# First RMS norm reads its gain from PSUM, with a reworked PE warm-up, a split start-up transpose, and a short matmul trial in the last down projection

A Trainium2 kernel in Tile, reviewed for correctness before it was run.

## The reference

~~~python
import jax, jax.numpy as jnp
from jax import lax
import numpy as np
D_MODEL = 1024
BATCH = 1
SEQ = 512
DEPTH = 1
CHUNK = 64
LEFT_CHUNKS = 8
BAND = (LEFT_CHUNKS + 1) * CHUNK
N_HEADS = 8
HEAD_DIM = 64
D_ATTN = N_HEADS * HEAD_DIM
REL_CLIP = 128
D_CONV = 512
CONV_WIDTH = 31
N_BRANCH = 2
D_IN = 3 * D_ATTN + 2 * D_CONV + N_BRANCH * D_MODEL
D_FF = 2816
EPS = 1e-6
kernel_name = "hybrid_chunked_attn_conformer_conv_macaron"
def rms_norm(x, g):
    xf = x.astype(jnp.float32)
    y = xf * lax.rsqrt(jnp.mean(xf * xf, axis=-1, keepdims=True) + EPS)
    return (y * g.astype(jnp.float32)).astype(x.dtype)
def layer_norm(x, g, b):
    xf = x.astype(jnp.float32)
    mu = jnp.mean(xf, axis=-1, keepdims=True)
    var = jnp.mean(jnp.square(xf - mu), axis=-1, keepdims=True)
    y = (xf - mu) * lax.rsqrt(var + EPS)
    return (y * g.astype(jnp.float32) + b.astype(jnp.float32)).astype(x.dtype)
def swiglu(x, w_gate, w_up, w_down):
    return (jax.nn.silu(x @ w_gate) * (x @ w_up)) @ w_down
def chunked_attention(q, k, v, rel_table):
    B, S, H, Dh = q.shape
    nc = S // CHUNK
    qc = q.reshape(B, nc, CHUNK, H, Dh)
    pad = ((0, 0), (LEFT_CHUNKS, 0), (0, 0), (0, 0), (0, 0))
    kp = jnp.pad(k.reshape(B, nc, CHUNK, H, Dh), pad)
    vp = jnp.pad(v.reshape(B, nc, CHUNK, H, Dh), pad)
    k_band = jnp.concatenate([kp[:, j:j + nc] for j in range(LEFT_CHUNKS + 1)], axis=2)
    v_band = jnp.concatenate([vp[:, j:j + nc] for j in range(LEFT_CHUNKS + 1)], axis=2)
    scores = jnp.einsum('bnqhd,bnkhd->bnhqk', qc, k_band).astype(jnp.float32) * (HEAD_DIM ** -0.5)
    qi = jnp.arange(CHUNK)[:, None]
    kj = jnp.arange(BAND)[None, :]
    dist = qi + LEFT_CHUNKS * CHUNK - kj
    idx = jnp.clip(dist, -REL_CLIP, REL_CLIP) + REL_CLIP
    bias = rel_table.astype(jnp.float32)[:, idx]
    scores = scores + bias[None, None]
    key_chunk = jnp.arange(nc)[:, None] + (jnp.arange(BAND) // CHUNK)[None, :] - LEFT_CHUNKS
    valid = (key_chunk >= 0)[None, :, None, None, :]
    scores = jnp.where(valid, scores, jnp.float32(-1e30))
    p = jax.nn.softmax(scores, axis=-1).astype(v.dtype)
    out = jnp.einsum('bnhqk,bnkhd->bnqhd', p, v_band)
    return out.reshape(B, S, H * Dh)
def conv_module(c_in, glu_bias, dw_w, dw_b, ln_g, ln_b, w_out):
    c = c_in + glu_bias
    c = c[..., :D_CONV] * jax.nn.sigmoid(c[..., D_CONV:])
    c = lax.conv_general_dilated(
        c, dw_w.astype(c.dtype), window_strides=(1,), padding=((CONV_WIDTH - 1, 0),),
        dimension_numbers=('NWC', 'WIO', 'NWC'), feature_group_count=D_CONV) + dw_b
    c = jax.nn.silu(layer_norm(c, ln_g, ln_b))
    return c @ w_out
def hybrid_mixer(u, w_in, gate_bias, rel_table, w_attn_out, conv_glu_bias, conv_dw_w,
                 conv_dw_b, conv_ln_g, conv_ln_b, conv_w_out, w_out):
    B, S, _ = u.shape
    proj = u @ w_in
    q, k, v, c_in, g = jnp.split(
        proj, [D_ATTN, 2 * D_ATTN, 3 * D_ATTN, 3 * D_ATTN + 2 * D_CONV], axis=-1)
    shp = (B, S, N_HEADS, HEAD_DIM)
    y_a = chunked_attention(q.reshape(shp), k.reshape(shp), v.reshape(shp), rel_table) @ w_attn_out
    y_b = conv_module(c_in, conv_glu_bias, conv_dw_w, conv_dw_b, conv_ln_g, conv_ln_b, conv_w_out)
    gates = jax.nn.sigmoid(g + gate_bias)
    merged = gates[..., :D_MODEL] * y_a + gates[..., D_MODEL:] * y_b
    return merged @ w_out
def setup_inputs(seed: int = 0) -> dict:
    key = jax.random.key(seed)
    ks = jax.random.split(key, 32)
    L, D = DEPTH, D_MODEL
    def w(k, shape, fan_in):
        return jax.random.normal(k, shape, jnp.float32) * (fan_in ** -0.5)
    def gain(k, shape):
        return 1.0 + 0.05 * jax.random.normal(k, shape, jnp.float32)
    def small(k, shape, s=0.02):
        return s * jax.random.normal(k, shape, jnp.float32)
    return {
        "x": jax.random.normal(ks[0], (BATCH, SEQ, D), jnp.float32),
        "ffn1_norm_pre": gain(ks[1], (L, D)),
        "ffn1_w_gate": w(ks[2], (L, D, D_FF), D),
        "ffn1_w_up": w(ks[3], (L, D, D_FF), D),
        "ffn1_w_down": w(ks[4], (L, D_FF, D), D_FF),
        "ffn1_norm_post": gain(ks[5], (L, D)),
        "mix_norm_pre": gain(ks[6], (L, D)),
        "w_in": w(ks[7], (L, D, D_IN), D),
        "gate_bias": small(ks[8], (L, N_BRANCH * D), 0.1),
        "rel_table": small(ks[9], (L, N_HEADS, 2 * REL_CLIP + 1), 0.5),
        "w_attn_out": w(ks[10], (L, D_ATTN, D), D_ATTN),
        "conv_glu_bias": small(ks[11], (L, 2 * D_CONV)),
        "conv_dw_w": w(ks[12], (L, CONV_WIDTH, 1, D_CONV), CONV_WIDTH),
        "conv_dw_b": small(ks[13], (L, D_CONV)),
        "conv_ln_g": gain(ks[14], (L, D_CONV)),
        "conv_ln_b": small(ks[15], (L, D_CONV)),
        "conv_w_out": w(ks[16], (L, D_CONV, D), D_CONV),
        "w_out": w(ks[17], (L, D, D), D),
        "mix_norm_post": gain(ks[18], (L, D)),
        "ffn2_norm_pre": gain(ks[19], (L, D)),
        "ffn2_w_gate": w(ks[20], (L, D, D_FF), D),
        "ffn2_w_up": w(ks[21], (L, D, D_FF), D),
        "ffn2_w_down": w(ks[22], (L, D_FF, D), D_FF),
        "ffn2_norm_post": gain(ks[23], (L, D)),
    }
def reference(x, ffn1_norm_pre, ffn1_w_gate, ffn1_w_up, ffn1_w_down, ffn1_norm_post,
              mix_norm_pre, w_in, gate_bias, rel_table, w_attn_out, conv_glu_bias,
              conv_dw_w, conv_dw_b, conv_ln_g, conv_ln_b, conv_w_out, w_out, mix_norm_post,
              ffn2_norm_pre, ffn2_w_gate, ffn2_w_up, ffn2_w_down, ffn2_norm_post):
    h = x
    for l in range(DEPTH):
        f = swiglu(rms_norm(h, ffn1_norm_pre[l]), ffn1_w_gate[l], ffn1_w_up[l], ffn1_w_down[l])
        h = h + 0.5 * rms_norm(f, ffn1_norm_post[l])
        m = hybrid_mixer(rms_norm(h, mix_norm_pre[l]), w_in[l], gate_bias[l], rel_table[l],
                         w_attn_out[l], conv_glu_bias[l], conv_dw_w[l], conv_dw_b[l],
                         conv_ln_g[l], conv_ln_b[l], conv_w_out[l], w_out[l])
        h = h + rms_norm(m, mix_norm_post[l])
        f = swiglu(rms_norm(h, ffn2_norm_pre[l]), ffn2_w_gate[l], ffn2_w_up[l], ffn2_w_down[l])
        h = h + 0.5 * rms_norm(f, ffn2_norm_post[l])
    return h
_drawn_inputs = setup_inputs
def setup_inputs(seed=0):
    import zlib
    import numpy as np
    out = dict(_drawn_inputs(seed))
    spreads = {}
    factors = {'conv_glu_bias': 3.653, 'conv_ln_b': 4.016, 'ffn2_norm_post': 3.676}
    for name, (base, spread) in spreads.items():
        noise = np.random.default_rng([zlib.crc32(name.encode()), seed]).standard_normal(out[name].shape)
        drawn = base * np.exp(spread * noise) if base else spread * noise
        out[name] = __import__('jax').numpy.asarray(drawn.astype(out[name].dtype))
    for name, factor in factors.items():
        out[name] = (out[name] * factor).astype(out[name].dtype)
    return out
~~~

## The kernel before

This version passed the check below.

~~~python
from contextlib import ExitStack
import concourse.bass as bass
import concourse.tile as tile
from concourse import mybir
from concourse.masks import make_identity
from concourse._compat import with_exitstack
F32 = mybir.dt.float32
F32R = mybir.dt.float32r
BF16 = mybir.dt.bfloat16
AF = mybir.ActivationFunctionType
ALU = mybir.AluOpType
P = 128
S = 512
D = 1024
NT = S // P
KD = D // P
FF = 2816
NF = FF // P
H = 8
DH = 64
DC = 512
NC = DC // P
CW = 31
CLIP = 128
TAB = 2 * CLIP + 1
TABP = 640
EPS = 1e-6
C_GATE = 0
C_GLU = C_GATE + 16
C_DWW = C_GLU + 8
C_DWB = C_DWW + NC * CW
C_LNG = C_DWB + NC
C_LNB = C_LNG + NC
C_ALL = C_LNB + NC
TAIL = 5
AHEAD = 3
HALF = S // 2
CONV_MAIN = 90
CONV_STEP = 8
GATE_ORDER = [(i, j) for j in range(6) for i in range(2)]
@with_exitstack
def kernel_body(
    ctx: ExitStack,
    tc: tile.TileContext,
    x: bass.AP,
    gains: bass.AP,
    chan: bass.AP,
    rel: bass.AP,
    w1: bass.AP,
    wm: bass.AP,
    w2: bass.AP,
    out: bass.AP,
):
    nc = tc.nc
    ctx.enter_context(tc.manual_schedule(engines={mybir.EngineType.Pool}))
    ALLP = slice(None)
    const = ctx.enter_context(tc.tile_pool(name="const", bufs=1))
    gpool = ctx.enter_context(tc.tile_pool(name="gpool", bufs=2))
    raws = ctx.enter_context(tc.tile_pool(name="raws", bufs=3))
    ring = ctx.enter_context(tc.tile_pool(name="ring", bufs=6))
    upool = ctx.enter_context(tc.tile_pool(name="upool", bufs=1))
    tmps = ctx.enter_context(tc.tile_pool(name="tmps", bufs=3))
    stat = ctx.enter_context(tc.tile_pool(name="stat", bufs=8))
    psum = ctx.enter_context(tc.tile_pool(name="psum", bufs=8, space=bass.MemoryType.PSUM))
    dram = ctx.enter_context(tc.tile_pool(name="dram", bufs=1, space=bass.MemoryType.DRAM))
    def bank():
        return psum.tile([P, 512], F32, name="ps")
    def two_banks():
        return [bank(), bank()]
    def wide():
        return tmps.tile([P, D], F32, name="xn")
    def split(hi, lo, src):
        nc.scalar.copy(out=hi, in_=src)
        nc.vector.tensor_tensor(out=lo, in0=src, in1=hi.bitcast(F32), op=ALU.subtract)
    blocks = [w[i] for w in (w1, wm, w2) for i in range(w.shape[0])]
    ready = []
    def prefetch(n):
        while blocks and len(ready) < n:
            raw = raws.tile([P, 1024], F32, name="raw")
            nc.sync.dma_start(out=raw, in_=blocks.pop(0))
            pair = (ring.tile([P, 1024], F32R, name="whi"), ring.tile([P, 1024], F32R, name="wlo"))
            split(pair[0], pair[1], raw)
            ready.append(pair)
    def weight(ahead=AHEAD):
        prefetch(ahead + 1)
        return ready.pop(0)
    def in_order():
        return tc.manual_schedule(engines={mybir.EngineType.PE, mybir.EngineType.DVE, mybir.EngineType.Activation})
    def part(pair, *idx):
        return pair[0][idx], pair[1][idx]
    def mm3(ps, a, b, start, stop):
        nc.tensor.matmul(ps, a[0], b[0], start=start, stop=False)
        nc.tensor.matmul(ps, a[0], b[1], start=False, stop=False)
        nc.tensor.matmul(ps, a[1], b[0], start=False, stop=stop)
    def gain(i):
        g = gpool.tile([P, D], F32, name="gain")
        nc.scalar.dma_start(out=g, in_=gains[i, :].partition_broadcast(P))
        return g
    def sums_of_squares(src, junk, scale):
        src = src if isinstance(src, list) else [src]
        n = D // len(src)
        sums = []
        for i, v in enumerate(src):
            sums.append(stat.tile([P, 1], F32, name="ss"))
            nc.scalar.activation(out=junk[:, i * n:(i + 1) * n], in_=v, func=AF.Square, scale=(scale / D) ** 0.5,
                                 accum_out=sums[i])
        return sums
    def rstd_from(sums, scale):
        ms = stat.tile([P, 1], F32, name="ms")
        if len(sums) > 1:
            nc.vector.scalar_tensor_tensor(ms, sums[0], scale * EPS, sums[1], op0=ALU.add, op1=ALU.add)
        else:
            nc.gpsimd.tensor_scalar(ms, sums[0], scale * EPS, None, op0=ALU.add)
        r = stat.tile([P, 1], F32, name="rstd")
        nc.gpsimd.tensor_tensor(r, ms, mhalf, op=ALU.pow)
        return r
    def norm(t, g, n=1):
        xn = wide()
        parts = [slice(i * D // n, (i + 1) * D // n) for i in range(n)]
        r = rstd_from(sums_of_squares([h[:, t, sl] for sl in parts], xn, 1.0), 1.0)
        for sl in parts:
            nc.vector.scalar_tensor_tensor(xn[:, sl], h[:, t, sl], r, g[:, sl], op0=ALU.mult, op1=ALU.mult)
        return xn
    def turn(t, xn, u):
        ts = slice(t * P, (t + 1) * P)
        pss = two_banks()
        for k in range(KD):
            nc.tensor.transpose(pss[k // 4][:, (k % 4) * P:(k % 4 + 1) * P], xn[:, k * P:(k + 1) * P], ident)
        for b, ps in enumerate(pss):
            ks = slice(4 * b, 4 * b + 4)
            split(u[0][:, ks, ts], u[1][:, ks, ts], ps.rearrange("p (k c) -> p k c", c=P))
    def add_normed(t, y, g, scale):
        tmp = wide()
        r = rstd_from(sums_of_squares(y, tmp, scale), scale)
        for i, v in enumerate(y):
            sl = slice(i * 512, (i + 1) * 512)
            nc.vector.scalar_tensor_tensor(tmp[:, sl], v, r, g[:, sl], op0=ALU.mult, op1=ALU.mult)
            nc.vector.tensor_tensor(out=h[:, t, sl], in0=h[:, t, sl], in1=tmp[:, sl], op=ALU.add)
    def new_u():
        return (upool.tile([P, KD, S], F32R, name="uh"), upool.tile([P, KD, S], F32R, name="ul"))
    def columns(w, u, ps, lo=0, hi=S, ks=range(KD), by_part=False):
        if by_part:
            for i, (wi, ui) in enumerate(((0, 0), (1, 0), (0, 1))):
                for k in ks:
                    nc.tensor.matmul(ps[:, lo:hi], w[wi][:, k * P:(k + 1) * P], u[ui][:, k, lo:hi],
                                     start=i == 0 and k == 0, stop=i == 2 and k == KD - 1)
            return
        for k in ks:
            mm3(ps[:, lo:hi], part(w, ALLP, slice(k * P, (k + 1) * P)),
                part(u, ALLP, k, slice(lo, hi)), k == 0, k == KD - 1)
    def rows(w, act, k, acc, t, start, stop, cols=(0, 1)):
        a = part(act, ALLP, k, slice(t * P, (t + 1) * P))
        for i, (ai, bi) in enumerate(((0, 0), (0, 1), (1, 0))):
            for n in cols:
                nc.tensor.matmul(acc[n], a[ai], w[bi][:, n * 512:(n + 1) * 512],
                                 start=start and i == 0, stop=stop and i == 2)
    def row_product(n, act, post, pre=None, turned=None):
        accs = [two_banks() for _ in range(NT)]
        for k in range(n - TAIL):
            w = weight()
            for t in range(NT):
                rows(w, act, k, accs[t], t, k == 0, False)
        ws = [weight(0) for _ in range(TAIL)]
        prefetch(2)
        def run(t, ks, cols=(0, 1)):
            for k in ks:
                rows(ws[k - n + TAIL], act, k, accs[t], t, k == 0, k == n - 1, cols)
        tail = range(n - TAIL, n)
        with in_order():
            for t in range(NT):
                if t < 2 or not turned:
                    if t == NT - 1:
                        for c in range(2):
                            run(t, tail, (c,))
                    else:
                        run(t, tail)
                else:
                    run(t, tail[:TAIL // 2])
                    turned(t - 2)
                    run(t, tail[TAIL // 2:])
                    pre(t - 1)
                    if t == NT - 1:
                        prefetch(3)
                post(t, accs[t])
                if t == 0 and pre:
                    pre(0)
    ident = const.tile([P, P], F32, name="ident")
    make_identity(nc, ident)
    h = const.tile([P, NT, D], F32, name="h")
    mhalf = const.tile([P, 1], F32, name="mhalf")
    nc.vector.memset(mhalf, -0.5)
    first = stat.tile([P, 1], F32, name="first")
    nc.scalar.activation(out=first, in_=mhalf, func=AF.Silu)
    def load_x(t):
        nc.sync.dma_start(out=h[:, t, :], in_=x[t * P:(t + 1) * P, :])
    row = wide()
    nc.scalar.dma_start(out=row[0:1, :], in_=gains[0:1, :])
    load_x(0)
    load_x(1)
    g_pre = gpool.tile([P, D], F32, name="gain")
    with tc.tile_pool(name="warm", bufs=1) as wp, tc.manual_schedule(engines={mybir.EngineType.PE}):
        ones = wp.tile([P, P], F32, name="ones")
        nc.vector.memset(ones, 1.0)
        wr = wp.tile([P, 512], F32R, name="wr")
        nc.vector.memset(wr.bitcast(F32), 1.0)
        wb = wp.tile([P, 512], BF16, name="wb")
        nc.vector.memset(wb, 1.0)
        warm = bank()
        for _ in range(6):
            nc.tensor.matmul(warm, wr[:, 0:P], wr, start=True, stop=True)
        for b, ps in enumerate(two_banks()):
            sl = slice(b * 512, (b + 1) * 512)
            nc.tensor.matmul(ps, ones[0:1, :], row[0:1, sl], start=True, stop=True)
            nc.scalar.copy(out=g_pre[:, sl], in_=ps)
        for i in range(4):
            nc.tensor.matmul(warm, wr[:, i * P:(i + 1) * P], wr, start=True, stop=True)
        for i in range(8):
            c0 = max(i - 4, 0) * P
            nc.tensor.matmul(warm, wb[:, c0:c0 + P], wb, start=True, stop=True)
    ch = const.tile([P, C_ALL], F32, name="ch")
    tab_d = dram.tile([H, TABP], F32, name="tab_d")
    def ffn(u, steps, post, pre=None, turned=None, between=None):
        with tc.tile_pool(name="ffn_h", bufs=1) as hp:
            ht = (hp.tile([P, NF, S], F32R, name="hth"), hp.tile([P, NF, S], F32R, name="htl"))
            def hidden(j, ps):
                sh = wide()
                nc.scalar.activation(out=sh[:, 0:S], in_=ps[0], func=AF.Silu)
                nc.vector.tensor_tensor(out=sh[:, S:], in0=sh[:, 0:S], in1=ps[1], op=ALU.mult)
                split(ht[0][:, j, :], ht[1][:, j, :], sh[:, S:])
            ws = []
            head = len(steps)
            pss = [two_banks() for _ in range(head // 2)]
            with in_order():
                for lo in (0, HALF):
                    for i in range(head):
                        if lo == 0:
                            for step in steps[i]:
                                step()
                            ws.append(weight(0))
                        columns(ws[i], u, pss[i // 2][i % 2], lo, lo + HALF, by_part=lo == 0)
            for j, ps in enumerate(pss):
                hidden(j, ps)
            if between:
                between()
            for j in range(head // 2, NF):
                ps = two_banks()
                for i in range(2):
                    columns(weight(), u, ps[i])
                hidden(j, ps)
            row_product(NF, ht, post, pre, turned)
    xns = {}
    u1 = new_u()
    def pre1(t):
        xns[t] = norm(t, g_pre)
    def turned0(t):
        turn(t, xns[t], u1)
    with in_order():
        pre1(0)
        pre1(1)
        prefetch(1)
        load_x(2)
        turned0(0)
        turned0(1)
        prefetch(2)
        load_x(3)
        pre1(2)
    umix = []
    later = {}
    def constants():
        later["post"] = gain(1)
        later["mix"] = gain(2)
        nc.scalar.dma_start(out=ch, in_=chan)
        tab = wide()
        nc.scalar.dma_start(out=tab[0:H, 0:TAB], in_=rel)
        nc.vector.tensor_scalar(tab[0:H, 0:TAB], tab[0:H, 0:TAB], -1.0, None, op0=ALU.mult)
        nc.vector.tensor_copy(out=tab[0:H, TAB:TABP], in_=tab[0:H, TAB - 1:TAB].broadcast_to([H, TABP - TAB]))
        nc.scalar.dma_start(out=tab_d, in_=tab[0:H, 0:TABP])
    def post1(t, y):
        add_normed(t, y, later["post"], 4.0)
    def pre_mix(t):
        xns[t] = norm(t, later["mix"], 2)
    def turned1(t):
        if not umix:
            umix.append(new_u())
        turn(t, xns[t], umix[0])
    def do(f, *args):
        return lambda: f(*args)
    ffn(u1, [[], [do(prefetch, 2), do(pre1, 3)], [do(prefetch, 2), do(turned0, 2)], [do(prefetch, 2), do(turned0, 3)]],
        post1, pre_mix, turned1, constants)
    um = umix[0]
    with tc.tile_pool(name="mix", bufs=1) as mix:
        att = (mix.tile([P, NC, S], F32R, name="atth"), mix.tile([P, NC, S], F32R, name="attl"))
        acc = mix.tile([P, NC, S], F32, name="acc")
        cs = {}
        sgs = {}
        pools = {}
        def conv(j):
            for w in range(CW):
                wc = ch[:, C_DWW + j * CW + w:C_DWW + j * CW + w + 1]
                if w == 0:
                    nc.vector.tensor_scalar(acc[:, j, :], cs[j][:, 0:S], wc, ch[:, C_DWB + j:C_DWB + j + 1],
                                            op0=ALU.mult, op1=ALU.add)
                else:
                    nc.vector.scalar_tensor_tensor(acc[:, j, :], cs[j][:, w:w + S], wc, acc[:, j, :],
                                                   op0=ALU.mult, op1=ALU.add)
                yield
        def room_for_gates(j):
            if j < 3:
                return wide()
            if j < 5:
                return gpool.tile([P, D], F32, name="gain")
            if j == 5:
                return mix.tile([P, D], F32, name="sg")
            if j == 6:
                return pools["mixb"].tile([P, D], F32, name="sg6")
            pools["acc"] = mix.tile([P, 2 * D], F32, name="acc")
            return pools["acc"][:, 0:D]
        def gate(i, j, ps):
            if i == 0:
                sgs[j] = room_for_gates(j)
            c0 = C_GATE + 8 * i + j
            nc.scalar.activation(out=sgs[j][:, i * S:(i + 1) * S], in_=ps, func=AF.Identity,
                                 bias=ch[:, c0:c0 + 1])
        def centred():
            cn = []
            for t in range(NT):
                tp = bank()
                for j in range(NC):
                    nc.tensor.transpose(tp[:, j * P:(j + 1) * P], acc[:, j, t * P:(t + 1) * P], ident)
                st = stat.tile([P, 6], F32, name="bst")
                nc.vector.bn_stats(st, tp)
                mv = stat.tile([P, 2], F32, name="bmv")
                nc.vector.bn_aggr(mv, st)
                va = stat.tile([P, 1], F32, name="ms")
                nc.gpsimd.tensor_scalar(va, mv[:, 1:2], EPS, None, op0=ALU.add)
                r = stat.tile([P, 1], F32, name="rstd")
                nc.gpsimd.tensor_tensor(r, va, mhalf, op=ALU.pow)
                cn.append((tp, mv, r))
            for t, (tp, mv, r) in enumerate(cn):
                cn[t] = mix.tile([P, CW - 1 + S], F32, name="c", bufs=NC)
                nc.vector.tensor_scalar(cn[t][:, 0:S], tp, mv[:, 0:1], r, op0=ALU.subtract, op1=ALU.mult)
            return cn
        with tc.tile_pool(name="attn", bufs=1) as ap, tc.tile_pool(name="attn2", bufs=2) as ap2:
            vs = ap.tile([P, NT, H, 2 * DH], F32R, name="vs")
            def glu(j, ps):
                c = cs[j] = mix.tile([P, CW - 1 + S], F32, name="c", bufs=NC)
                nc.vector.memset(c[:, 0:CW - 1], 0.0)
                sb = wide()[:, 0:S]
                c0 = C_GLU + j
                nc.scalar.activation(out=sb, in_=ps[1], func=AF.Sigmoid, bias=ch[:, c0 + NC:c0 + NC + 1])
                nc.vector.scalar_tensor_tensor(c[:, CW - 1:], ps[0], ch[:, c0:c0 + 1], sb,
                                               op0=ALU.add, op1=ALU.mult)
            def values(t, ps):
                for k in range(KD):
                    mm3(ps, part(um, ALLP, k, slice(t * P, (t + 1) * P)),
                        part(wv[k // 2], ALLP, slice((k % 2) * 512, (k % 2 + 1) * 512)), k == 0, k == KD - 1)
                split(vs[:, t, :, 0:DH], vs[:, t, :, DH:], ps.rearrange("p (h d) -> p h d", h=H))
            mix_steps = [[do(prefetch, 5), do(pre_mix, 3)], [], [], [do(turned1, 2), do(prefetch,3)], [], [do(turned1, 3)]]
            with in_order():
                pcs = [two_banks() for _ in range(3)]
                wc = []
                for i in range(6):
                    for step in mix_steps[i]:
                        step()
                    wc.append(weight(0))
                    columns(wc[i], um, pcs[i // 2][i % 2], 0, HALF, by_part=True)
                for i in range(6):
                    columns(wc[i], um, pcs[i // 2][i % 2], HALF, S)
                    prefetch(min(i + 1, 3))
                    if i % 2:
                        glu(i // 2, pcs[i // 2])
            wv = [weight(0) for _ in range(4)]
            for t in range(NT):
                values(t, bank())
            def queries_keys(ps):
                kls = [ap.tile([P, S], F32R, name=f"kl{e}") for e in range(2)]
                qs = [ap.tile([P, S], F32R, name=f"q{e}") for e in range(2)]
                khs = [ap.tile([P, S], F32R, name=f"k{e}") for e in range(2)]
                own = (slice(0, DH), slice(DH, P))
                for rs, q, kh in zip(own, qs, khs):
                    nc.scalar.mul(out=q[rs, :], in_=ps[0][rs, :], mul=-(DH ** -0.5))
                    nc.scalar.copy(out=kh[rs, :], in_=ps[1][rs, :])
                for rs, ro, q, kh, kl in zip(own, own[::-1], qs, khs, kls):
                    nc.vector.scalar_tensor_tensor(q[ro, :], ps[0][rs, :], -(DH ** -0.5), q[rs, :].bitcast(F32),
                                                   op0=ALU.mult, op1=ALU.subtract)
                    nc.vector.tensor_tensor(out=kl[rs, :], in0=ps[1][rs, :], in1=kh[rs, :].bitcast(F32), op=ALU.subtract)
                    nc.scalar.copy(out=kh[ro, :], in_=kh[rs, :].bitcast(F32))
                    nc.scalar.copy(out=kl[ro, :], in_=kl[rs, :].bitcast(F32))
                return list(zip(qs, khs, kls))
            biases = [ap.tile([P, S], F32, name=f"bias{i}") for i in range(2)]
            for t in biases:
                nc.vector.memset(t[0:64, 0:64], 1e30)
            def positions(hd):
                for lo, c0 in ((0, 64), (64, 0)):
                    nc.scalar.dma_start(out=biases[hd % 2][lo:lo + 64, c0:S], in_=bass.AP(
                        tensor=tab_d.tensor, offset=tab_d.offset + hd * TABP + 1 + lo + c0, ap=[[1, 64], [1, S - c0]]))
            def exponents(sc, n, bias):
                s = ap2.tile([P, S], F32, name="s", bufs=4)
                mx = stat.tile([P, 1], F32, name="mx")
                nc.vector.tensor_tensor_reduce(s[:, 0:n], sc, bias[:, 0:n][:, ::-1], 1.0, 3e38,
                                               op0=ALU.add, op1=ALU.min, accum_out=mx)
                sm = stat.tile([P, 1], F32, name="sm")
                nc.scalar.activation(out=s[:, 0:n], in_=s[:, 0:n], func=AF.Exp, bias=mx, scale=-1.0, accum_out=sm)
                return s, sm, n
            def normalize(s, sm, n):
                ri = stat.tile([P, 1], F32, name="ri")
                nc.vector.reciprocal(ri, sm)
                nc.scalar.activation(out=s[:, 0:n], in_=s[:, 0:n], func=AF.Copy, scale=ri)
            def pieces(pick, n):
                ps = [bank() for _ in range(n)]
                for i in range(n):
                    w = weight()
                    for ks in (range(0, KD // 2), range(KD // 2, KD)):
                        columns(w, um, ps[i], ks=ks)
                        yield
                pick(ps)
            got = {}
            def take_qk(ps):
                got["qk"] = queries_keys(ps)
            def stream():
                for i, j in GATE_ORDER:
                    yield from pieces(lambda ps: gate(i, j, ps[0]), 1)
                    if i == 0 and j + 1 < H // 2:
                        yield from pieces(take_qk, 2)
            positions(0)
            fill = stream()
            def scores(hd):
                q, kh, kl = got["qk"][hd % 2]
                ss = []
                if hd + 1 < H:
                    positions(hd + 1)
                for tq in range(NT):
                    sc = bank()
                    n = (tq + 1) * P
                    qs = slice(tq * P, n)
                    nc.tensor.matmul(sc[:, 0:n], q[:, qs], kh[:, 0:n], start=True, stop=False)
                    nc.tensor.matmul(sc[:, 0:n], q[:, qs], kl[:, 0:n], start=False, stop=True)
                    ss.append(exponents(sc[:, 0:n], n, biases[hd % 2]))
                return ss
            def turn_exponents(ss):
                pt = (ap.tile([P, 3, S], F32R, name="pth"), ap.tile([P, 3, S], F32R, name="ptl"))
                for tq in range(NT):
                    tp = bank()
                    for tk in range(tq + 1):
                        nc.tensor.transpose(tp[:, tk * P:(tk + 1) * P], ss[tq][0][:, tk * P:(tk + 1) * P], ident)
                    n = min(tq + 1, 3)
                    qs = slice(tq * P, (tq + 1) * P)
                    split(pt[0][:, 0:n, qs], pt[1][:, 0:n, qs], tp[:, 0:n * P].rearrange("p (k c) -> p k c", c=P))
                    if tq == 3:
                        split(pt[0][:, 1, 0:P], pt[1][:, 1, 0:P], tp[:, 3 * P:])
                    if tq % 2:
                        next(fill)
                return pt
            def weighted(hd, pt):
                rs = slice(hd % 2 * DH, (hd % 2 + 1) * DH)
                po = bank()
                for tk in range(NT):
                    r, c0, c1 = (tk, tk * P, S) if tk < 3 else (1, 0, P)
                    for i, p in enumerate(pt):
                        nc.tensor.matmul(po[:, tk * P:], vs[:, tk, hd, :], p[:, r, c0:c1],
                                         start=tk + i == 0, stop=tk == NT - 1 and i == 1)
                both = ap2.tile([P, S], F32, name="both", bufs=1)
                nc.scalar.copy(out=both[0:DH, :], in_=po[DH:, :])
                nc.vector.tensor_tensor(out=both[rs, :], in0=po[0:DH, :], in1=both[0:DH, :], op=ALU.add)
                split(att[0][rs, hd // 2, :], att[1][rs, hd // 2, :], both[rs, :])
            for _ in pieces(take_qk, 2):
                pass
            last = pieces(lambda ps: glu(NC - 1, ps), 2)
            for _ in range(2):
                next(last)
            ss = scores(0)
            for _ in last:
                pass
            for hd in range(H):
                next(fill)
                for v in ss:
                    normalize(*v)
                next(fill)
                pt = turn_exponents(ss)
                if hd + 1 < H:
                    ss = scores(hd + 1)
                weighted(hd, pt)
            taps = (None for j in range(NC) for _ in conv(j))
            def conv_steps(n):
                for _ in range(n):
                    next(taps, None)
            conv_steps(CONV_MAIN)
            with tc.manual_schedule(engines={mybir.EngineType.DVE}):
                for _ in fill:
                    conv_steps(CONV_STEP)
        with tc.tile_pool(name="mixb", bufs=1) as mb:
            pools["mixb"] = mb
            cv = (mb.tile([P, NC, S], F32R, name="cvh"), mb.tile([P, NC, S], F32R, name="cvl"))
            def swished(cn):
                for j in range(NC):
                    tp = bank()
                    for t in range(NT):
                        nc.tensor.transpose(tp[:, t * P:(t + 1) * P], cn[t][:, j * P:(j + 1) * P], ident)
                    sw = pools["acc"][:, D + (j % 2) * S:D + (j % 2 + 1) * S]
                    nc.scalar.activation(out=sw, in_=tp, func=AF.Silu, scale=ch[:, C_LNG + j:C_LNG + j + 1],
                                         bias=ch[:, C_LNB + j:C_LNB + j + 1])
                    split(cv[0][:, j, :], cv[1][:, j, :], sw)
            m = (mb.tile([P, KD, S], F32R, name="mh"), mb.tile([P, KD, S], F32R, name="ml"))
            def merge(j):
                w = weight()
                sg = sgs[j]
                nc.scalar.activation(out=sg, in_=sg, func=AF.Sigmoid)
                for i, src in enumerate((att, cv)):
                    ps = bank()
                    for k in range(4):
                        c0 = (4 * i + k) * P
                        mm3(ps, part(w, ALLP, slice(c0, c0 + P)), part(src, ALLP, k), k == 0, k == 3)
                    sl = slice(i * S, (i + 1) * S)
                    nc.vector.tensor_tensor(out=sg[:, sl], in0=sg[:, sl], in1=ps, op=ALU.mult)
                nc.vector.tensor_tensor(out=sg[:, 0:S], in0=sg[:, 0:S], in1=sg[:, S:], op=ALU.add)
                split(m[0][:, j, :], m[1][:, j, :], sg[:, 0:S])
            def gate_pieces(j):
                for i in range(2):
                    ps = bank()
                    columns(weight(), um, ps)
                    gate(i, j, ps)
                    yield
            with in_order():
                for _ in gate_pieces(6):
                    conv_steps(CONV_STEP)
                conv_steps(NC * CW)
                cn = centred()
                last = gate_pieces(7)
                next(last)
                swished(cn)
                next(last)
            with tc.manual_schedule(engines={mybir.EngineType.Activation}):
                for j in range(KD):
                    merge(j)
            g_post = gain(3)
            g_pre = gain(4)
            u2 = []
            def post_mix(t, y):
                add_normed(t, y, g_post, 1.0)
            def pre2(t):
                xns[t] = norm(t, g_pre, 2)
            def turned2(t):
                if not u2:
                    u2.append(new_u())
                turn(t, xns[t], u2[0])
            row_product(KD, m, post_mix, pre2, turned2)
    g_last = gain(5)
    def post2(t, y):
        if t < NT - 1:
            add_normed(t, y, g_last, 4.0)
            nc.sync.dma_start(out=out[t * P:(t + 1) * P, :], in_=h[:, t, :])
            return
        tmp = wide()
        halves = [slice(0, D // 2), slice(D // 2, D)]
        sums = sums_of_squares(y, wide(), 4.0)
        nc.vector.tensor_tensor(out=tmp[:, halves[0]], in0=y[0], in1=g_last[:, halves[0]], op=ALU.mult)
        r = rstd_from(sums, 4.0)
        nc.vector.tensor_tensor(out=tmp[:, halves[1]], in0=y[1], in1=g_last[:, halves[1]], op=ALU.mult)
        for i, sl in enumerate(halves):
            nc.vector.scalar_tensor_tensor(tmp[:, sl], tmp[:, sl], r, h[:, t, sl], op0=ALU.mult, op1=ALU.add)
            (nc.sync, nc.scalar)[i].dma_start(out=out[t * P:(t + 1) * P, sl], in_=tmp[:, sl])
    ffn(u2[0], [[do(prefetch, 5), do(pre2, 3)], [], [], [do(turned2, 2), do(prefetch, 3)], [], [do(turned2, 3)]], post2)
def _column_blocks(w):
    import numpy as np
    k, n = w.shape
    return np.ascontiguousarray(w.reshape(k // P, P, n // P, P).transpose(2, 1, 0, 3)).reshape(n // P, P, k)
def _ffn_blocks(gate, up, down):
    import numpy as np
    gu = np.stack([_column_blocks(gate), _column_blocks(up)], axis=1)
    return np.concatenate([gu.reshape(-1, P, D), down.reshape(NF, P, D)])
def _mixer_blocks(w_in, w_attn_out, conv_w_out, w_out):
    import numpy as np
    q, k, v = w_in[:, 0:512], w_in[:, 512:1024], w_in[:, 1024:1536]
    a, b, g = w_in[:, 1536:2048], w_in[:, 2048:2560], w_in[:, 2560:]
    vb = v.reshape(4, 2, P, 512).transpose(0, 2, 1, 3).reshape(4, P, 1024)
    cb = np.stack([_column_blocks(a), _column_blocks(b)], axis=1).reshape(-1, P, D)
    qk = np.stack([_column_blocks(q), _column_blocks(k)], axis=1)
    gb = _column_blocks(g)
    yb = np.concatenate([_column_blocks(w_attn_out), _column_blocks(conv_w_out)], axis=2)
    order = [cb[0:6], vb, qk[0], cb[6:8]]
    for i, j in GATE_ORDER:
        order.append(gb[KD * i + j][None])
        if i == 0 and j + 1 < H // 2:
            order.append(qk[j + 1])
    order += [gb[6::KD], gb[7::KD], yb]
    return np.concatenate(order + [w_out.reshape(KD, P, D)])
def kernel(**inputs):
    import numpy as np
    import concourse.bacc as _bacc
    import concourse.tile as _tile
    from concourse import mybir as _mybir
    from concourse.bass_utils import run_bass_kernel_spmd as _run
    a = {n: np.asarray(v) for n, v in inputs.items()}
    one = {n: v[0] for n, v in a.items()}
    def cols(v):
        return v.reshape(-1, P).T
    dw = one["conv_dw_w"].reshape(CW, NC, P).transpose(2, 1, 0).reshape(P, NC * CW)
    chan = np.concatenate([cols(one["gate_bias"]), cols(one["conv_glu_bias"]), dw, cols(one["conv_dw_b"]),
                           cols(one["conv_ln_g"]), cols(one["conv_ln_b"])], axis=1)
    gains = np.stack([one[n] for n in ("ffn1_norm_pre", "ffn1_norm_post", "mix_norm_pre", "mix_norm_post",
                                       "ffn2_norm_pre", "ffn2_norm_post")])
    ins = {
        "x": one["x"],
        "gains": gains,
        "chan": chan,
        "rel": one["rel_table"],
        "w1": _ffn_blocks(one["ffn1_w_gate"], one["ffn1_w_up"], one["ffn1_w_down"]),
        "wm": _mixer_blocks(one["w_in"], one["w_attn_out"], one["conv_w_out"], one["w_out"]),
        "w2": _ffn_blocks(one["ffn2_w_gate"], one["ffn2_w_up"], one["ffn2_w_down"]),
    }
    nc = _bacc.Bacc("TRN2", target_bir_lowering=False, num_devices=1, dynamic_dma_scratch_size=1024)
    arrays, args = {}, []
    for name, v in ins.items():
        v = np.ascontiguousarray(v)
        arrays[f"in_{name}"] = v
        args.append(nc.dram_tensor(f"in_{name}", v.shape, _mybir.dt.from_np(v.dtype), kind="ExternalInput").ap())
    args.append(nc.dram_tensor("out_0", (S, D), F32, kind="ExternalOutput").ap())
    with _tile.TileContext(nc) as tc:
        kernel_body(tc, *args)
    r = _run(nc, [arrays], core_ids=[0])
    return r.results[0]["out_0"].reshape(1, S, D)
~~~

## The change

The start-up path is shortened. The first norm's gain row is broadcast by two K=1 matmuls and stays in PSUM, where the norm reads it directly instead of from an SBUF copy. The first two token tiles are scaled and transposed half by half, with the low-part subtractions issued after all four high-part copies. The PE is warmed by identity transposes rather than matmuls on constant tiles. In the last down projection, a short series of matmuls of several kinds runs into a spare bank while the last tile's norm proceeds, without touching the result.

~~~diff
--- before.py
+++ after.py
@@ -32,8 +32,9 @@
 C_LNG = C_DWB + NC
 C_LNB = C_LNG + NC
 C_ALL = C_LNB + NC
 TAIL = 5
+WARM = 13
 AHEAD = 3
 HALF = S // 2
 CONV_MAIN = 90
 CONV_STEP = 8
@@ -180,11 +181,24 @@
                     run(t, tail[TAIL // 2:])
                     pre(t - 1)
                     if t == NT - 1:
                         prefetch(3)
+                if t == NT - 1 and not pre:
+                    trial(act, ws[0])
                 post(t, accs[t])
                 if t == 0 and pre:
                     pre(0)
+    def trial(act, w):
+        ps = bank()
+        probe, probe16 = later["probes"]
+        for i in range(4):
+            nc.tensor.matmul(ps, probe[:, i * P:(i + 1) * P], probe, start=True, stop=True)
+        for i in range(4):
+            nc.tensor.matmul(ps, probe16[:, i * P:(i + 1) * P], probe16, start=True, stop=True)
+        for i in range(4):
+            nc.tensor.matmul(ps, act[0][:, 0, 0:P], w[0][:, 0:512], start=True, stop=True)
+        for i in range(3):
+            nc.tensor.matmul(ps[:, 0:256], act[0][:, 0, i * P:(i + 1) * P], w[0][:, 0:256], start=True, stop=True)
     ident = const.tile([P, P], F32, name="ident")
     make_identity(nc, ident)
     h = const.tile([P, NT, D], F32, name="h")
     mhalf = const.tile([P, 1], F32, name="mhalf")
@@ -196,28 +210,19 @@
     row = wide()
     nc.scalar.dma_start(out=row[0:1, :], in_=gains[0:1, :])
     load_x(0)
     load_x(1)
-    g_pre = gpool.tile([P, D], F32, name="gain")
     with tc.tile_pool(name="warm", bufs=1) as wp, tc.manual_schedule(engines={mybir.EngineType.PE}):
-        ones = wp.tile([P, P], F32, name="ones")
+        ones = wp.tile([1, P], F32, name="ones")
         nc.vector.memset(ones, 1.0)
-        wr = wp.tile([P, 512], F32R, name="wr")
-        nc.vector.memset(wr.bitcast(F32), 1.0)
-        wb = wp.tile([P, 512], BF16, name="wb")
-        nc.vector.memset(wb, 1.0)
         warm = bank()
-        for _ in range(6):
-            nc.tensor.matmul(warm, wr[:, 0:P], wr, start=True, stop=True)
-        for b, ps in enumerate(two_banks()):
-            sl = slice(b * 512, (b + 1) * 512)
-            nc.tensor.matmul(ps, ones[0:1, :], row[0:1, sl], start=True, stop=True)
-            nc.scalar.copy(out=g_pre[:, sl], in_=ps)
-        for i in range(4):
-            nc.tensor.matmul(warm, wr[:, i * P:(i + 1) * P], wr, start=True, stop=True)
-        for i in range(8):
-            c0 = max(i - 4, 0) * P
-            nc.tensor.matmul(warm, wb[:, c0:c0 + P], wb, start=True, stop=True)
+        for _ in range(WARM):
+            nc.tensor.transpose(warm[:, 0:P], ident, ident)
+        g_first = two_banks()
+        for b, ps in enumerate(g_first):
+            nc.tensor.matmul(ps, ones, row[0:1, b * 512:(b + 1) * 512], start=True, stop=True)
+            for _ in range(3):
+                nc.tensor.transpose(warm[:, 0:P], ident, ident)
     ch = const.tile([P, C_ALL], F32, name="ch")
     tab_d = dram.tile([H, TABP], F32, name="tab_d")
     def ffn(u, steps, post, pre=None, turned=None, between=None):
         with tc.tile_pool(name="ffn_h", bufs=1) as hp:
@@ -226,8 +231,13 @@
                 sh = wide()
                 nc.scalar.activation(out=sh[:, 0:S], in_=ps[0], func=AF.Silu)
                 nc.vector.tensor_tensor(out=sh[:, S:], in0=sh[:, 0:S], in1=ps[1], op=ALU.mult)
                 split(ht[0][:, j, :], ht[1][:, j, :], sh[:, S:])
+            if not pre:
+                probes = [hp.tile([P, 512], F32R, name="probe"), hp.tile([P, 512], BF16, name="probe16")]
+                nc.vector.memset(probes[0].bitcast(F32), 1.0)
+                nc.vector.memset(probes[1], 1.0)
+                later["probes"] = probes
             ws = []
             head = len(steps)
             pss = [two_banks() for _ in range(head // 2)]
             with in_order():
@@ -249,19 +259,44 @@
                 hidden(j, ps)
             row_product(NF, ht, post, pre, turned)
     xns = {}
     u1 = new_u()
+    def stats1(t):
+        xn = wide()
+        xns[t] = xn, rstd_from(sums_of_squares(h[:, t, :], xn, 1.0), 1.0)
+    def scaled1(t, b):
+        xn, r = xns[t]
+        sl = slice(b * 512, (b + 1) * 512)
+        nc.vector.scalar_tensor_tensor(xn[:, sl], h[:, t, sl], r, g_first[b], op0=ALU.mult, op1=ALU.mult)
     def pre1(t):
-        xns[t] = norm(t, g_pre)
+        stats1(t)
+        scaled1(t, 0)
+        scaled1(t, 1)
     def turned0(t):
-        turn(t, xns[t], u1)
+        turn(t, xns[t][0], u1)
+    def quarter(t, b):
+        ps = bank()
+        for k in range(4):
+            c0 = (4 * b + k) * P
+            nc.tensor.transpose(ps[:, k * P:(k + 1) * P], xns[t][0][:, c0:c0 + P], ident)
+        to = [u[:, 4 * b:4 * b + 4, t * P:(t + 1) * P] for u in u1]
+        src = ps.rearrange("p (k c) -> p k c", c=P)
+        nc.scalar.copy(out=to[0], in_=src)
+        return lambda: nc.vector.tensor_tensor(out=to[1], in0=src, in1=to[0].bitcast(F32), op=ALU.subtract)
     with in_order():
-        pre1(0)
-        pre1(1)
+        stats1(0)
+        stats1(1)
+        lows = []
+        for b in range(2):
+            for t in range(2):
+                scaled1(t, b)
         prefetch(1)
         load_x(2)
-        turned0(0)
-        turned0(1)
+        for b in range(2):
+            for t in range(2):
+                lows.append(quarter(t, b))
+        for low in lows:
+            low()
         prefetch(2)
         load_x(3)
         pre1(2)
     umix = []
~~~

## The check

The check is the build for the chip, then a run in the instruction-level simulator with its race detector on. The run must end, and the outputs must be finite and agree with the reference within bounds. The ways it can end:

A. it passes
B. a data race: two accesses to the same memory (SBUF, PSUM or DRAM) that nothing orders, a PSUM bank conflict among them
C. a semaphore race: a wait that different increments can meet, or an increment or clear that is not ordered with a wait and can change what the wait sees
D. deadlock or hang: instructions wait on each other for ever, whether the build finds the cycle, the simulator stops, or the run times out
E. NaN or inf turns up in an output or on the way
F. wrong values: finite, but they differ from the reference by more than the check allows
G. a read of memory that was never written or still holds another tile's data, or an access out of bounds
H. the build refuses the kernel: no space, an operand or instruction that the hardware rules do not allow, or a check of the builder such as low-precision accumulation
I. the chip stops the program with an error

## The review, before the run

**PSUM slots at start-up (8, one tag).** `warm` takes one slot, `g_first` two and the four `quarter` banks four, which makes seven. `warm` is dead after the last warm-up transpose. The quarters are dead after `for low in lows: low()`. `g_first` lives until `scaled1(3, 1)`, inside `do(pre1, 3)` of the first head.

The head adds four `pss` banks, and each `turn` adds two. Even if the four `pss` banks and the two of one `turn` were live at once with `g_first`, the count is 2+4+2 = 8. In program order `pre1(3)` comes before both `turned0(2)` and `turned0(3)`, so the real peak is lower. PE, DVE and Activation are in program order here, as Pool is throughout. With at most eight banks live in that order, every slot wait here points at an earlier instruction, and no cycle forms.

**`g_first` operand.** `scalar_tensor_tensor(xn[:, sl], h[:, t, sl], r, g_first[b], ...)` has one PSUM tensor input; `h` and `r` are in SBUF. That respects the one-PSUM-input limit on the Trainium skill's PSUM page. Each bank is written whole by one `start=True, stop=True` matmul. The later transposes write only `warm`, which is a different bank.

**`xn` slots (3).** `row`, xn0 and xn1 fill them. xn2 takes `row`'s slot after the gain matmuls. xn3 takes xn0's slot after `quarter(0, 1)`. Both releases precede the need.

**Half-by-half order.** `scaled1(t, b)` writes columns `b*512..`. `quarter(t, b)` transposes columns `(4b+k)*128`, the same half, into `u[:, 4b:4b+4, tP:(t+1)P]`. That matches `turn`. Each closure captures its own `src` and `to`, and each low part reads the high part just copied. The arithmetic equals the old `split`.

**Names.** `xns[t]` is a tuple only for `stats1`/`turned0`; `pre_mix` and `pre2` still store plain tiles. `g_pre` is now bound only at `gain(4)`, before `pre2` runs. `later` exists before either `ffn` call. `trial` is guarded by `not pre`, as is the creation of the probes, so both occur only in the last FFN.

**`gpool`.** One fewer tile passes through its two slots, so `gain(2)` no longer waits for the first gain.

**The trial.** `row_product` holds all eight banks in `accs`. The trial's `bank()` comes after `post(0)` to `post(2)`, so it reuses a bank already read out. `post(3)` reads only `accs[3]`. `ws[0]` and `act[0]` were written long before, and no more weights need the ring. The result is never read, as with the old `warm`. Operand dtypes match within each matmul. The memset through `bitcast(F32)` for an F32R operand was already used for `wr`.

**Probe memsets.** They write `ffn_h` memory that earlier mixer pools occupied. They may have to wait for those tiles to be released, but nothing in `row_product(KD, ...)` or the second head waits on the probes.

**SBUF space, the least trusted place.** Bytes per partition, with 32-byte padding:
- const 17568
- gpool 8192
- raws 12288
- ring 49152
- upool 32768
- tmps 12288
- stat 9×8×32 = 2304

These sum to 134560. The `ffn_h` pair adds 90112, and the probes add 2048+1024. The total is 227744.

The SBUF page gives 224 KiB active, and `dynamic_dma_scratch_size=1024` leaves about 228352, so roughly 600 bytes are free. The attention phase of the passing version already needs 134560+37376+55296 = 227232. The new peak is only 512 bytes above a size known to build. It fits unless hidden constants take more than about 600 bytes.

**Numerics.** The order `(h*r)*g` is unchanged, and the gain comes from the same 1.0×g product. Warm-up values reach nothing.

**Uninitialised reads.** Only `row[0:1]` is read, and the DMA writes it. `ones` is now `[1, P]` and is wholly set. The trial reads only written tiles.

Chances: A 89%, B 2%, C 1%, D 2%, E 0.5%, F 1%, G 1%, H 3%, I 0.5%.

Forecast: A

## The result

The version passed the check.

## An earlier try

An earlier version of this change was refused by the build:

~~~text
ValueError: Not enough space for pool "attn2" with 10 kb per partition, max_allocated=0 in MemoryType.SB. There was 7.9375 kb per partition left
  Pool allocated at kernel.py:372
  line 652, in kernel: kernel_body(tc, *args)
~~~

From that version to this one:

~~~diff
--- before.py
+++ after.py
@@ -189,6 +189,7 @@
                     pre(0)
     def trial(act, w):
         ps = bank()
+        probe, probe16 = later["probes"]
         for i in range(4):
             nc.tensor.matmul(ps, probe[:, i * P:(i + 1) * P], probe, start=True, stop=True)
         for i in range(4):
@@ -231,6 +232,11 @@
                 nc.scalar.activation(out=sh[:, 0:S], in_=ps[0], func=AF.Silu)
                 nc.vector.tensor_tensor(out=sh[:, S:], in0=sh[:, 0:S], in1=ps[1], op=ALU.mult)
                 split(ht[0][:, j, :], ht[1][:, j, :], sh[:, S:])
+            if not pre:
+                probes = [hp.tile([P, 512], F32R, name="probe"), hp.tile([P, 512], BF16, name="probe16")]
+                nc.vector.memset(probes[0].bitcast(F32), 1.0)
+                nc.vector.memset(probes[1], 1.0)
+                later["probes"] = probes
             ws = []
             head = len(steps)
             pss = [two_banks() for _ in range(head // 2)]
@@ -588,10 +594,6 @@
         for i, sl in enumerate(halves):
             nc.vector.scalar_tensor_tensor(tmp[:, sl], tmp[:, sl], r, h[:, t, sl], op0=ALU.mult, op1=ALU.add)
             (nc.sync, nc.scalar)[i].dma_start(out=out[t * P:(t + 1) * P, sl], in_=tmp[:, sl])
-    probe = const.tile([P, 512], F32R, name="probe")
-    nc.vector.memset(probe.bitcast(F32), 1.0)
-    probe16 = const.tile([P, 512], BF16, name="probe16")
-    nc.vector.memset(probe16, 1.0)
     ffn(u2[0], [[do(prefetch, 5), do(pre2, 3)], [], [], [do(turned2, 2), do(prefetch, 3)], [], [do(turned2, 3)]], post2)
 def _column_blocks(w):
     import numpy as np
~~~

## Why

**SBUF space.** This is the riskiest place, and the refused build decides it. That version took `probe` and `probe16` from `const`, although the calls stood in code order just before the last `ffn`. `const` is open for the whole kernel, so their 2048 + 1024 = 3072 bytes per partition were also charged during attention.

The build refused `attn2`, which needs 10 KiB (four `s` tiles and one `both`), with "7.9375 kb per partition left", or 8128 bytes. Without the probes, 8128 + 3072 = 11200 bytes remain. `attn2` then fits with 960 to spare.

The passing version takes the probes from `hp`, under `if not pre:`, so only the last FFN pays. The same message gives that margin. The review's sizes put the attention phase at 227232 bytes. Adding the 960 spare gives 228192 usable. The last FFN needs 134560 + 90112 + 3072 = 227744, which leaves about 448. A `probe16` in F32 would take 1024 more and, by this count, would not fit; not run.

**Trial bank.** `accs` holds all eight banks in the last `row_product`. The trial stands under `if t == NT - 1 and not pre:`, after `post(0)` to `post(2)` and before `post(3)`. PE follows code order, and the bank it waits for is released by reads that come earlier in code.

Suppose the call stood inside `in_order()` but ahead of the `t` loop. The waiter would be the first trial matmul. The holder would be `accs[0]`, released only by `post(0)`, which needs `run(0)`, and that lies behind the trial in PE order. That would be a deadlock; not run.

The trial writes only its own `ps`, which nothing reads. Aimed at `accs[3]`, its `start=True` matmuls would overwrite the sums that `post(3)` reads; not run.

**Start-up banks.** `warm`, `g_first` and four quarters make seven of eight. `g_first` is last read in `pre1(3)`, a step of trip i = 1 of the first head. `turned0(2)` and `turned0(3)` follow at i = 2 and i = 3, so their bank pairs do not compete with it.

**Deferred low parts.** `quarter` is a function, so each returned lambda keeps its own `src` and `to`. The same lambda written inline in the loop would see only the last values. The low halves of the other three quarters would stay unwritten, and the first FFN would read them; not run.

**Half-by-half order.** `scaled1(t, b)` writes columns `b * 512` to `(b + 1) * 512`. `quarter(t, b)` transposes from `(4 * b + k) * P`, the same 512 columns, into `4 * b:4 * b + 4` of `u1`, the blocks `turn` fills. The subtraction reads the high part that the copy has just written, as in `split`, so the numbers do not change.

**Gain in PSUM.** `g_first[b]` is the only PSUM operand of the norm's instruction; `h` and `r` lie in SBUF. The K=1 matmul with ones is the same product that the earlier version copied to SBUF.

**What stays open.** The refused build stopped at space, so it says nothing about ordering or values. Those rest on the one passing run and on reading the code. The 448 bytes are arithmetic, not a printed figure. No run shown keeps the rest of the change and leaves out the trial or the new warm-up.

## On a chip

The pass does not show whether the new warm-up warms the PE: the Trainium skill's page "TensorE: Matmul & The Clock Gate" says transposes do not count as PE activity in the way matmuls do, so the `WARM` identity transposes may leave the array at its slow clock. That concerns speed only, because the code never reads `warm` or the trial's `ps`. No chip run is shown.

## The review in hindsight

The forecast was right. The deciding step was the space sum under "SBUF space, the least trusted place". It added the probes to the last FFN's peak and compared it with the attention phase of a version known to build: "The new peak is only 512 bytes above a size known to build." The refused build of the earlier version confirms that space was a place where this change could fail.

The margin was somewhat optimistic. The review had "roughly 600 bytes" free, from the page's total less the scratch. The refused build's message points to about 160 bytes used elsewhere, which leaves about 448. The review allowed for this with its clause on hidden constants, so the conclusion stands.

The ordering claims were closed by code as well: the trial's bank by its place after `post(2)`, and `g_first` by the step order of the first head.

## What to carry to other kernels

When a change adds a scratch tile, charge it to every phase in which its pool is open, not to the place of its `tile()` call; a tile needed only at the end can make a much earlier phase run out of space. Add up each phase's bytes per partition, and use the free space printed in a refused build to correct the sum. Taking the tile from the pool of the phase that uses it, and only on the call that needs it, was enough here.
